# A change to a kernel

A Trainium2 kernel in raw Bass. Each change is traced through the code before it is run; then its result is given, and at the end why.

## The inputs

From the reference program:

~~~python
D_MODEL = 1024
BATCH = 1
SEQ = 512
DEPTH = 2
H_A = 8
D_A = 64
H_I = 4
D_I = 64
TOPK_MAX = 256
H_B = 4
D_B = 64
D_FF = 2816
CONV_W = 3
PLE_DIM = 256
ROPE_THETA = 10000.0
Q_BLOCK = 128
EPS = 1e-6
W_A = H_A * D_A
W_B = H_B * 2 * D_B
N_IN = W_A + D_A + D_A + H_I * D_I + D_I + H_I + 2 * (H_B * 2 * D_B) + W_B + 2 * D_MODEL
DEPTH_2 = 1
CHUNK = 64
N_PREV_CHUNKS = 8
BAND = (N_PREV_CHUNKS + 1) * CHUNK
HEAD_DIM = 64
N_HEADS_ATTN = 8
N_HEADS_RWKV = 8
D_ATTN = N_HEADS_ATTN * HEAD_DIM
D_RWKV = N_HEADS_RWKV * HEAD_DIM
REL_CLIP = 128
DECAY_LORA = 64
AAA_LORA = 64
MV_LORA = 32
GATE_LORA = 160
N_GROUPS = 4
EXPERTS_PER_GROUP = 8
N_EXPERTS = N_GROUPS * EXPERTS_PER_GROUP
TOP_K_IN_GROUP = 2
D_EXPERT = 256
D_PLE = 256
DEEPNORM_ALPHA = (2 * DEPTH_2) ** 0.25
DEEPNORM_BETA = (8 * DEPTH_2) ** -0.25
LN_EPS = 1e-5
GN_EPS = 64e-5
NEG_INF = -1e30
Q0 = 0
K0 = D_ATTN
V0 = 2 * D_ATTN
RW0 = 3 * D_ATTN
RW_COLS = 3 * D_RWKV + DECAY_LORA + AAA_LORA + GATE_LORA
def setup_inputs(seed=0):
    out = dict(first_inputs(seed))
    for name, value in second_inputs(seed + 1).items():
        if name != "x":
            out[name + "_2"] = value
    return out
def setup_inputs(seed=0):
    import zlib
    import numpy as np
    out = dict(_drawn_inputs(seed))
    spreads = {}
    factors = {'g_qa': 5.098,
     'g_ka': 5.593,
     'lam_q1': 2.971,
     'lam_k2': 2.721,
     'g_ple_norm': 3.547,
     'rel_bias_2': 44.139,
     'decay_up_2': 6.228,
     'aaa_base_2': 8.0,
     'k_k_2': 200.0,
     'k_a_2': 8.0,
     'r_k_2': 3.493,
     'gn_g_2': 30.923,
     'gn_b_2': 78.153,
     'router_grp_bias_2': 6.672,
     'router_exp_bias_2': 22.042}
    for name, (base, spread) in spreads.items():
        noise = np.random.default_rng([zlib.crc32(name.encode()), seed]).standard_normal(out[name].shape)
        drawn = base * np.exp(spread * noise) if base else spread * noise
        out[name] = __import__('jax').numpy.asarray(drawn.astype(out[name].dtype))
    for name, factor in factors.items():
        out[name] = (out[name] * factor).astype(out[name].dtype)
    return out
~~~

## The kernel

This version passes the check below. Parts that the changes do not touch are left out, as marked.

~~~python
import math
from contextlib import ExitStack
import numpy as np
import concourse.bass as bass
from concourse import mybir
F32 = mybir.dt.float32
F32R = mybir.dt.float32r
ALU = mybir.AluOpType
ACT = mybir.ActivationFunctionType
AX = mybir.AxisListType
T = 512
D = 1024
KT = 8
NEG = -1.0e30
GONE = -3.0e38
EPS = 1e-6
LN_EPS = 1e-5
GN_EPS = 64e-5
ALPHA = 2.0 ** 0.25
BLK = 2048
# ... lines 21 to 26 stand in the diff
    parts = {}
    out = []
    at = 0
    def put(name, a):
        nonlocal at
        a = np.asarray(a, np.float32).reshape(128, -1)
        parts[name] = (at, at + a.shape[1])
        at += a.shape[1]
        out.append(a)
    p = np.arange(128)
    put("ident", np.eye(128))
    put("ones", np.ones((128, 128)))
    put("blk", (p[:, None] // 64) == (p[None, :] // 64))
    swap = (p // 64) * 64 + (p % 64 + 32) % 64
    put("rot", (p[:, None] == swap[None, :]))
    inv = (np.float32(1) / np.power(np.float32(10000), np.arange(0, 64, 2, dtype=np.float32) / np.float32(64))).astype(np.float32)
    ang = (np.arange(T, dtype=np.float32)[:, None] * inv[None, :]).astype(np.float64).T
    cos, sin = np.cos(ang)[p % 32], np.sin(ang)[p % 32]
    put("cos", cos)
    put("sin", np.where((p % 64 < 32)[:, None], -sin, sin))
    x = np.arange(T)
# ... lines 48 to 80 left out
class Queue:
# ... lines 82 to 85 left out
    def w(self, *tickets):
        for t in tickets:
            if t is None:
                continue
            if isinstance(t, list):
                self.w(*t)
                continue
            sem, name, value = t
            if self.seen.get(name, 0) < value:
                self.engine.wait_ge(sem, value)
                self.seen[name] = value
    def inc(self, ins):
        self.count += 1
        ins.then_inc(self.sem, 1)
        return (self.sem, self.name, self.count)
    def last(self):
        return (self.sem, self.name, self.count) if self.count else None
# ... lines 103 to 105 left out
        self.free = []
class Pool:
    def __init__(self, aps):
        self.slots = [Slot(a) for a in aps]
    def get(self):
        assert self.slots, "no slot is free"
        return self.slots.pop(0)
    def put(self, slot, *tickets):
        slot.free = list(tickets)
        self.slots.append(slot)
def program(nc, A, out, sizes, cparts, stop=None, dbg=None):
# ... lines 117 to 119 left out
    with ctx:
# ... lines 121 to 125 left out
        P = Queue(pe, sem("s_pe"), "pe")
        V = Queue(dve, sem("s_dve"), "dve")
        S = Queue(act, sem("s_act"), "act")
        G = Queue(pool, sem("s_pool"), "pool")
        Y = Queue(sync, None, "sync")
        class Dma:
            def __init__(self, name):
                self.sem, self.name, self.n = sem(name), name, 0
            def start(self, queue, dst, src):
                self.n += 16
                queue.engine.dma_start(dst, src).then_inc(self.sem, 16)
                return (self.sem, self.name, self.n)
        hT = sb("hT", [128, KT, T])
        XH = sb("XH", [128, KT, T], F32R)
        XL = sb("XL", [128, KT, T], F32R)
        raw = sb("raw", [128, 2, BLK])
        wh = sb("wh", [128, 3, BLK], F32R)
        wl = sb("wl", [128, 3, BLK], F32R)
        cst = sb("cst", [128, n_const])
        sml = sb("sml", [128, n_small])
        NAR = 15120
        base = (nc.sbuf_base + 31) // 32 * 32
        ar = sb("arena", [128, NAR])
        rounded = nc.alloc_sbuf_tensor_at("arena_rounded", [128, NAR], F32R, offset=base)
# ... lines 150 to 155 stand in the diff
        xtok = nc.dram_tensor("xtok", (T, D), F32, kind="Internal").ap()
        ytok = nc.dram_tensor("ytok", (2 * T, D), F32, kind="Internal").ap()
        scr = sb("scr", [128, 9, T])
        tiny = sb("tiny", [128, 256])
        weight = tiny[:, 0:8]
        def C(name):
            a, b = cparts[name]
            return cst[:, a:b]
        def K(name, j=None):
            a, b = sp[name]
            return sml[:, a:b] if j is None else sml[:, a + j:a + j + 1]
        banks = Pool([ctx.enter_context(nc.psum_tensor(f"bank{i}", [128, T], F32))[:, :] for i in range(8)])
        scratch = Pool([scr[:, i, :] for i in range(9)])
        def everything():
            return [P.last(), V.last(), S.last(), G.last()]
        d_c, d_s, d_x = Dma("d_c"), Dma("d_s"), Dma("d_x")
        t_c = d_c.start(Y, cst[:, :], A["consts"])
        t_s = d_s.start(Y, sml[:, :], A["small"])
        t_x = d_x.start(Y, hT[:, :, :], A["xT"])
        for q in (P, V, S, G):
            q.w(t_c, t_s, t_x)
        d_raw = [Dma(f"d_raw{i}") for i in range(2)]
        class Stream:
# ... lines 179 to 185 left out
            def load(self):
# ... lines 187 to 189 left out
                if n >= 2:
                    Y.w(*self.split_t[n - 2])
                k = sizes[n]
                self.raw_t.append(d_raw[n % 2].start(Y, raw[:, n % 2, 0:k], A["W"][n, :, 0:k]))
# ... lines 194 to 210 left out
            def next(self, n_cols):
                n = self.used
                self.used += 1
                while self.split <= n:
                    self.cut()
                P.w(*self.split_t[n])
                k = sizes[n]
                return [x[:, n % 3, 0:k].rearrange("p (k n) -> p k n", n=n_cols) for x in (wh, wl)]
            def finished(self, ticket):
                self.done[self.used - 1] = ticket
                while self.split < self.used + 2:
                    if self.split >= len(sizes) or (self.split >= 3 and self.split - 3 not in self.done):
                        break
                    self.cut()
        stream = Stream()
        for _ in range(2):
            stream.load()
        bg = []
        def background(n):
            while n and bg:
                if next(bg[0], None) is None:
                    bg.pop(0)
                n -= 1
        later = []
        def settle(n):
            while n and later:
# ... lines 237 to 249 stand in the diff
            n = len(ks)
            for i, (k, xh, xl, *ready) in enumerate(ks):
                P.w(*(ready or [x_ready[k] if ks is xk else None]))
                a, z = first and i == 0, last and i == n - 1
                pe.matmul(ps, h[:, k, c0:c1], xh, start=a, stop=False)
                pe.matmul(ps, h[:, k, c0:c1], xl, start=False, stop=False)
                mm = pe.matmul(ps, l[:, k, c0:c1], xh, start=False, stop=z)
            return P.inc(mm)
        def linear(n_cols, ks, evac, step=3):
            w = stream.next(n_cols)
            got = []
            for i in range((n_cols + 127) // 128):
                m = min(128, n_cols - 128 * i)
                b = banks.get()
                P.w(*b.free)
                t = products(b.ap[0:m, :], w, None, ks, 128 * i, 128 * i + m, True, True)
                got.append((b, t))
            stream.finished(t)
            for i, (b, t) in enumerate(got):
                evac(i, b, t)
            settle(3)
            background(step)
        def natural(n_cols, evac):
            h, l = stream.next(n_cols)
            got = []
            for ti in range(4):
                b = banks.get()
                P.w(*b.free)
                tt = slice(128 * ti, 128 * ti + 128)
                for k in range(KT):
                    P.w(x_ready[k])
                    pe.matmul(b.ap[:, 0:n_cols], XH[:, k, tt], h[:, k, :], start=k == 0, stop=False)
                    pe.matmul(b.ap[:, 0:n_cols], XL[:, k, tt], h[:, k, :], start=False, stop=False)
                    mm = pe.matmul(b.ap[:, 0:n_cols], XH[:, k, tt], l[:, k, :], start=False, stop=k == KT - 1)
                got.append((b, P.inc(mm)))
            stream.finished(got[-1][1])
# ... lines 286 to 289 left out
        xk = [(k, XH[:, k, :], XL[:, k, :]) for k in range(KT)]
        x_ready = [None] * KT
        def tz(a, b=None):
            return tiny[:, a:a + 1] if b is None else tiny[:, a:b]
        cols = [0]
        def tiny4():
            cols[0] = (cols[0] + 1) % 16
            return 160 + 4 * cols[0]
        class Running:
            def __init__(self, square=True):
                self.square, self.acc, self.t = square, None, None
            def add(self, src, *ready):
                if self.acc is None:
# ... lines 303 to 362 left out
        def rms(gain, run):
# ... lines 364 to 371 left out
            for k in range(KT + 1):
                if k < KT:
# ... lines 374 to 380 left out
                if k:
                    u, tu_, th = us[k - 1]
                    V.w(tu_, th)
                    x_ready[k - 1] = V.inc(dve.tensor_tensor(XL[:, k - 1, :], u.ap, XH[:, k - 1, :].bitcast(F32),
                                                             ALU.subtract))
                    scratch.put(u, x_ready[k - 1], th)
            banks.put(b, tu)
            return fence
        def layer_norm(g, b_, j, run, split=True):
# ... lines 390 to 401 left out
            for k in range(KT):
# ... lines 403 to 407 left out
                for ti in range(4):
                    mm = pe.matmul(b2.ap[:, ti:ti + 1], s.ap[:, 128 * ti:128 * ti + 128], C("ones")[:, 0:1],
                                   start=k == 0 and ti == 0, stop=k == KT - 1,
# ... lines 411 to 418 left out
            for k in range(KT + 1):
                if k < KT:
# ... lines 421 to 431 left out
                if k:
                    u, tn_, th = us[k - 1]
                    if split:
                        V.w(tn_, th)
                        x_ready[k - 1] = V.inc(dve.tensor_tensor(XL[:, k - 1, :], hT[:, k - 1, :],
# ... lines 437 to 440 left out
        def rope(dst, t_dst, scale=None):
# ... lines 442 to 453 left out
            if scale is not None:
                sb_, ts = scale
                V.w(ts, t3)
# ... lines 457 to 459 left out
        class HeadNorm:
# ... lines 461 to 465 left out
            def add(self, dst, gain, b, t):
# ... lines 467 to 469 left out
                ts = S.inc(act.activation(s.ap, b.ap, ACT.Square))
                V.w(ts)
                td = V.inc(dve.tensor_scalar(dst, b.ap, K(gain, 0), None, ALU.mult))
                banks.put(b, ts, td)
                P.w(ts)
                a, _ = cparts["hsel"]
# ... lines 476 to 479 left out
            def close(self, put):
# ... lines 481 to 490 left out
                a, _ = cparts["hbr"]
# ... lines 492 to 549 left out
            t = P.inc(mm)
            scratch.put(o, t)
            yield True
            if finish:
                yield from finish(acc[0], t)
        def A_(off, n):
            return ar[:, off:off + n]
        def A3(off, k, n=T):
            return ar[:, off:off + k * n].rearrange("p (k n) -> p k n", n=n)
        def evac_add(n0, run=None):
            def f(i, b, t):
                V.w(t)
                t = V.inc(dve.tensor_tensor(hT[:, n0 + i, :], b.ap, hT[:, n0 + i, :], ALU.add))
                banks.put(b, t)
                if run:
                    run.add(hT[:, n0 + i, :], t)
            return f
        def dump(src, *tickets):
            d = Dma("d_dump")
# ... lines 569 to 590 stand in the diff
                for i in range(2):
                    for which, X in ((0, XA), (1, XB)):
                        b = banks.get()
                        P.w(*b.free)
                        t = products(b.ap, w, None, [(4 * which + k, X[0][:, k, :], X[1][:, k, :]) for k in range(4)],
                                     128 * i, 128 * i + 128, True, True)
                        done.append((i, which, b, t))
                stream.finished(t)
                for i, which, b, t in done:
                    s, ts = sg[which, i]
                    o = mixf[:, 2 * j + i, :]
                    V.w(t, ts)
                    if which == 0:
                        t0 = V.inc(dve.tensor_tensor(o, b.ap, s.ap, ALU.mult))
                        banks.put(b, t0)
                        scratch.put(s, t0)
                    else:
                        t1 = V.inc(dve.tensor_tensor(s.ap, b.ap, s.ap, ALU.mult))
                        banks.put(b, t1)
# ... lines 610 to 615 left out
            for k in range(KT):
                x_ready[k] = split_x(XH[:, k, :], XL[:, k, :], mixf[:, k, :], t2)
        def first_layer(li, run, run_out):
# ... lines 619 to 646 left out
                def f(b, t):
                    V.w(t)
                    td = V.inc(dve.tensor_copy(dst, b.ap))
                    banks.put(b, td)
                    def turn():
                        ready[name] = rope(dst, td)
                        yield True
                    later.append(turn())
                return f
            hk = HeadNorm(1)
            linear(256, xk, lambda i, b, t: keep(A_(KI, 512), "ki")(b, t) if i == 0 else keep(A_(QI, 512), "qi0")(b, t))
            linear(256, xk, lambda i, b, t: keep(A_(QI + 512, 512), "qi1")(b, t) if i == 0
# ... lines 659 to 712 left out
            for j in range(2):
                linear(256, xk, lambda i, b, t, j=j: hn.add(A_(QA + 512 * (2 * j + i), 512), f"gqa{li}", b, t), 8)
# ... lines 715 to 717 left out
            for j in range(2):
                linear(256, xk, lambda i, b, t, j=j: hn.add(A_(QB + 512 * (2 * j + i), 512), f"gqb{li}", b, t), 8)
            later.append(hn.close(tqb.__setitem__))
            hn = HeadNorm(4)
            for j in range(2):
                linear(256, xk, lambda i, b, t, j=j: hn.add(A_(KB + 512 * (2 * j + i), 512), f"gkb{li}", b, t), 8)
# ... lines 724 to 727 left out
                def f(ti, b, t):
                    V.w(t)
                    td = V.inc(dve.tensor_copy(vb[:, ti, c0:c0 + 256], b.ap[:, 0:256]))
                    banks.put(b, td)
                    tvb.append(td)
# ... lines 733 to 735 left out
            obh = arr_r[:, 0:2048].rearrange("p (k n) -> p k n", n=T)
            obl = arr_r[:, OBL:OBL + 2048].rearrange("p (k n) -> p k n", n=T)
# ... lines 738 to 742 left out
            last = {}
            def diff_head(ti, h, acc):
# ... lines 745 to 753 left out
                while two:
                    two = [g for g in two if next(g, None) is not None]
                    last["qk"] = P.last()
# ... lines 757 to 782 left out
                ts = S.inc(act.activation(s.ap, acc.ap, ACT.Copy))
                tq = S.inc(act.activation(q.ap, acc.ap, ACT.Square))
                banks.put(acc, tq)
                yield True
                b, t = total(q, tq)
                yield True
                r, t = inverse_root(b, t, 1.0 / 128, EPS)
                V.w(t, ts)
                t = V.inc(dve.scalar_tensor_tensor(out=s.ap, in0=s.ap, scalar=K(f"gsub{li}", 0), in1=r.ap,
                                                   op0=ALU.mult, op1=ALU.mult))
                scratch.put(r, t)
                V.w(t)
                t = V.inc(dve.tensor_scalar(s.ap, s.ap, 1.0 - lam_init, None, ALU.mult))
                yield True
                s3 = s.ap.rearrange("p (h n) -> p h n", h=4)
                tt = slice(128 * ti, 128 * ti + 128)
                last["ob"] = split_x(obh[:, :, tt], obl[:, :, tt], s3, t)
                scratch.put(s, last["ob"])
            jobs = []
# ... lines 802 to 808 stand in the diff
            S.w(last["qk"])
            V.w(last["qk"])
            P.w(ready["wv", 3])
            def keep_oa(ti):
                def f(acc, t):
                    a3 = acc.ap.rearrange("p (h n) -> p h n", h=4)
                    tt = slice(128 * ti, 128 * ti + 128)
                    last["oa"] = split_x(oah[:, :, tt], oal[:, :, tt], a3, t)
                    banks.put(acc, last["oa"])
                    yield True
                return f
            def out_of(h):
                r0 = 64 * (h % 2)
                return lambda b: b.ap[r0:r0 + 64, 128 * (h // 2):128 * (h // 2) + 128]
            jobs = []
            for ti in range(4):
                n = 128 * (ti + 1)
                mask = C("causal")[:, 512 - n:512] if ti == 0 else mb[:, ti, 0:n]
                acc = []
                for h in range(8):
                    r0 = 64 * (h % 2)
                    jobs.append(attend(A_(QA + 512 * (h // 2), 512)[r0:r0 + 64, 128 * ti:128 * ti + 128],
# ... lines 831 to 837 stand in the diff
            for j in range(4):
                linear(256, xk, evac_add(2 * j, run))
            if stop == f"mix{li}":
                return
            rms(f"gffn{li}", run)
            run = Running()
            f0 = 0
            for c in FCH:
                uh = arr_r[:, 0:4096].rearrange("p (k n) -> p k n", n=T)
                ul = arr_r[:, 4096:8192].rearrange("p (k n) -> p k n", n=T)
                fence = [P.last()]
                S.w(*fence)
                V.w(*fence)
                ready_u = {}
                for j in range(0, c, 2):
                    conv = {}
                    def evac_conv(which, j=j):
                        def f(i, b, t):
                            fi = f0 + j + i + 22 * which
                            s = scratch.get()
                            S.w(t, *s.free)
                            t0 = S.inc(act.activation(s.ap, b.ap, ACT.Identity, scale=K(f"cw2{li}", fi),
                                                      bias=K(f"cb{li}", fi)))
                            V.w(t0, t)
                            t1 = V.inc(dve.scalar_tensor_tensor(out=s.ap[:, 1:T], in0=b.ap[:, 0:T - 1],
                                                                scalar=K(f"cw1{li}", fi), in1=s.ap[:, 1:T],
                                                                op0=ALU.mult, op1=ALU.add))
                            V.w(t1)
                            t2 = V.inc(dve.scalar_tensor_tensor(out=s.ap[:, 2:T], in0=b.ap[:, 0:T - 2],
                                                                scalar=K(f"cw0{li}", fi), in1=s.ap[:, 2:T],
                                                                op0=ALU.mult, op1=ALU.add))
                            banks.put(b, t0, t2)
                            if which == 0:
                                S.w(t2)
                                t2 = S.inc(act.activation(s.ap, s.ap, ACT.Gelu_apprx_tanh))
                                conv[i] = (s, t2)
                            else:
                                g, tg = conv[i]
                                V.w(t2, tg)
                                t3 = V.inc(dve.tensor_tensor(s.ap, s.ap, g.ap, ALU.mult))
                                scratch.put(g, t3)
                                t4 = split_x(uh[:, j + i, :], ul[:, j + i, :], s.ap, t3)
                                scratch.put(s, t4)
                                ready_u[j + i] = t4
                        return f
                    linear(256, xk, evac_conv(0))
                    linear(256, xk, evac_conv(1))
                ku = [(k, uh[:, k, :], ul[:, k, :], ready_u[k]) for k in range(c)]
                for j in range(4):
                    linear(256, ku, evac_add(2 * j, run if c == FCH[-1] and f0 + c == 22 else None))
# ... lines 888 to 890 left out
            Y.w(*rms(f"gple{li}", run))
            pt = A3(0, 2)
            ph = arr_r[:, 1024:2048].rearrange("p (k n) -> p k n", n=T)
            pl = arr_r[:, 2048:3072].rearrange("p (k n) -> p k n", n=T)
            pp = A3(4096, 8)
            t = d_p.start(Y, pt, A["pT"][li])
# ... lines 897 to 900 left out
            for j in range(4):
                def f(i, b, t, j=j):
                    s = scratch.get()
                    S.w(t, *s.free)
                    ts = S.inc(act.activation(s.ap, b.ap, ACT.Sigmoid))
                    banks.put(b, ts)
                    V.w(ts)
                    t1 = V.inc(dve.tensor_tensor(s.ap, s.ap, pp[:, 2 * j + i, :], ALU.mult))
                    V.w(t1)
                    t1 = V.inc(dve.tensor_tensor(hT[:, 2 * j + i, :], hT[:, 2 * j + i, :], s.ap, ALU.add))
                    scratch.put(s, t1)
                    run_out.add(hT[:, 2 * j + i, :], t1)
                linear(256, xk, f)
        def embed(ph, pl, pp):
            w = stream.next(1024)
            for i in range(8):
# ... lines 917 to 920 left out
                if i == 7:
                    stream.finished(t)
# ... lines 923 to 927 left out
        d_p = Dma("d_p")
        run = Running()
        for k in range(KT):
# ... lines 931 to 945 left out
        for q in (V, S, P, Y):
# ... lines 947 to 949 left out
        d_b = Dma("d_b")
        t_b = d_b.start(Y, ar[:, BI:BI + 4096], A["bias"])
# ... lines 952 to 956 left out
        Y.w(*fence)
        t_hs = d_sp.start(Y, hsave, hT[:, :, :])
        rdy = {}
        def evac_to(dst, name):
            def f(i, b, t):
                S.w(t)
                rdy[name, i] = S.inc(act.activation(dst(i), b.ap, ACT.Copy))
                banks.put(b, rdy[name, i])
            return f
        for name, off in (("q", QO), ("k", KO)):
            for j in range(2):
                linear(256, xk, evac_to(lambda i, off=off, j=j: A_(off + 512 * (2 * j + i), 512), (name, j)))
        vn = A3(VO, 4)
        def evac_vn(c0):
            def f(ti, b, t):
                S.w(t)
                rdy["v"] = S.inc(act.activation(vn[:, ti, c0:c0 + 256], b.ap[:, 0:256], ACT.Copy))
                banks.put(b, rdy["v"])
# ... lines 975 to 980 left out
        last = {}
        def keep_ya(ti):
            def f(acc, t):
                S.w(t)
                last["ya"] = S.inc(act.activation(ya[:, :, 128 * ti:128 * ti + 128],
                                                  acc.ap.rearrange("p (h n) -> p h n", h=4), ACT.Copy))
                banks.put(acc, last["ya"])
                yield True
# ... lines 989 to 992 left out
        jobs = []
        for ti in range(4):
            n = 128 * (ti + 1)
            acc = []
            for h in range(8):
                r0 = 64 * (h % 2)
                j, i = divmod(h // 2, 2)
                jobs.append(attend(A_(QO + 512 * (h // 2), 512)[r0:r0 + 64, 128 * ti:128 * ti + 128],
# ... lines 1001 to 1004 left out
        units(jobs)
        Y.w(last["ya"])
        t_ys = d_sp2.start(Y, ysave, ya)
# ... lines 1008 to 1016 left out
        def mixed(dst, b, t, col, rows=128):
# ... lines 1018 to 1020 left out
            t1 = V.inc(dve.scalar_tensor_tensor(out=dst[:, 1:T], in0=b.ap[0:rows, 0:T - 1], scalar=K("mu", col)[0:rows, :],
                                                in1=dst[:, 1:T], op0=ALU.mult, op1=ALU.add))
            banks.put(b, t1)
            return t1
        def evac_lo(i, b, t):
# ... lines 1026 to 1029 left out
            else:
                t = mixed(GD[:, 0, :], b, t, 13)
                S.w(t)
                rdy["gd"] = S.inc(act.activation(GD[:, 0, :], GD[:, 0, :], ACT.Sigmoid))
        def evac_g1(i, b, t):
            t = mixed(GD[0:32, 1, :], b, t, 14, 32)
            S.w(t)
            rdy["gd"] = S.inc(act.activation(GD[0:32, 1, :], GD[0:32, 1, :], ACT.Sigmoid))
        linear(256, xk, evac_lo)
        linear(32, xk, evac_g1)
# ... lines 1040 to 1053 left out
        d_l = [Dma(f"d_l{i}") for i in range(2)]
        out_t = []
        def recurrence(j):
# ... lines 1057 to 1063 left out
            YT = Bt
# ... lines 1065 to 1070 left out
            Y.w(*lora.free)
            t_l = d_l[j % 2].start(Y, lora.ap[:, 0:384], A["lora"][j])
# ... lines 1073 to 1076 left out
            linear(256, xk, evac_rk)
            linear(128, xk, lambda i, b, t: rk.__setitem__(2, mixed(vT, b, t, 8 + j)))
            yield True
            def low_rank(r0, r1, dst, base):
# ... lines 1081 to 1085 left out
                t = S.inc(act.activation(dst, b.ap, ACT.Sigmoid, bias=K(base, j)))
# ... lines 1087 to 1113 left out
            ts = S.inc(act.activation(s.ap, kkT, ACT.Square))
            yield True
            b, t = total(s, ts, "blk")
# ... lines 1117 to 1275 left out
            for c in range(8):
# ... lines 1277 to 1325 left out
                for h in range(2):
                    hr = 64 * h
                    d = (slice(hr, hr + 64), slice(hr, hr + 64))
# ... lines 1329 to 1350 left out
            S.w(t, *s.free)
            ts = S.inc(act.activation(s.ap, YT, ACT.Square))
            yield True
            b, t = total(s, ts, "blk")
            yield True
            r, t = inverse_root(b, t, 1.0 / 64, GN_EPS)
            V.w(t)
            t = V.inc(dve.scalar_tensor_tensor(out=YT, in0=YT, scalar=K("gng", j), in1=r.ap, op0=ALU.mult, op1=ALU.mult))
            scratch.put(r, t)
            V.w(t)
            t = V.inc(dve.scalar_tensor_tensor(out=YT, in0=YT, scalar=K("gnb", j), in1=BV, op0=ALU.add, op1=ALU.add))
            b = banks.get()
            P.w(*b.free)
            pe.matmul(b.ap, lora.ap[:, 128:256], GD[:, 0, :], start=True, stop=False)
            tg = P.inc(pe.matmul(b.ap, lora.ap[0:32, 256:384], GD[0:32, 1, :], start=False, stop=True))
            scratch.put(lora, tg)
            yield True
            V.w(tg, t)
            t_yr = V.inc(dve.tensor_tensor(yr[:, j, :], b.ap, YT, ALU.mult))
# ... lines 1370 to 1382 stand in the diff
        t_yb = d_sp2.start(Y, ya, ysave)
        if stop in ("rwkv", "attn2"):
            V.w(t_yr, t_hr, t_yb)
            t = V.inc(dve.memset(hT[:, 0:4, :], 0.0))
            V.w(t)
            V.inc(dve.tensor_copy(hT[:, 0:4, :], ya))
            V.inc(dve.tensor_copy(hT[:, 4:8, :], yr))
            dump(hT[:, :, :])
            return
        fence = everything()
        for q in (V, S):
            q.w(*fence)
        XA = [arr_r[:, o:o + 2048].rearrange("p (k n) -> p k n", n=T) for o in (4096, 6144)]
        XB = [arr_r[:, o:o + 2048].rearrange("p (k n) -> p k n", n=T) for o in (8192, 10240)]
        t1 = split_x(XA[0], XA[1], ya, t_yb)
        V.w(t_hr)
        t2 = split_x(XB[0], XB[1], yr)
        gated_branches(XA, XB, [t1, t2], 0)
        run = Running(False)
        def evac_alpha(n0):
            def f(i, b, t):
                V.w(t)
                t = V.inc(dve.scalar_tensor_tensor(out=hT[:, n0 + i, :], in0=hT[:, n0 + i, :], scalar=ALPHA,
                                                   in1=b.ap, op0=ALU.mult, op1=ALU.add))
                banks.put(b, t)
                run.add(hT[:, n0 + i, :], t)
            return f
        for j in range(4):
            linear(256, xk, evac_alpha(2 * j))
# ... lines 1412 to 1424 left out
        d_m = Dma("d_m")
        Y.w(*fence)
        t_cm = d_m.start(Y, A_(MOEC, A["moec"].shape[1]), A["moec"])
# ... lines 1428 to 1431 left out
        for ti in range(4):
            for k in range(KT):
                mm = pe.matmul(b.ap[:, 36 * ti:36 * ti + 36], hT[:, k, 128 * ti:128 * ti + 128], wrt[:, k, :],
                               start=k == 0, stop=k == KT - 1)
        t = P.inc(mm)
        xn = A3(8192, 4, 1024)
        d_t = Dma("d_t")
        for ti in range(4):
# ... lines 1440 to 1449 left out
            Y.w(t1)
            t_tok = d_t.start(Y, xtok[128 * ti:128 * ti + 128, :], xn[:, ti, :])
# ... lines 1452 to 1456 left out
        banks.put(b, V.last())
# ... lines 1458 to 1469 left out
        S.w(V.last())
# ... lines 1471 to 1490 left out
        S.w(V.last())
# ... lines 1492 to 1499 left out
        before, count_to = cm[:, 0:128], cm[:, 128:256]
# ... lines 1501 to 1511 left out
        P.w(*b.free, *b2.free, V.last())
# ... lines 1513 to 1525 left out
        banks.put(b2, V.last())
        b2 = banks.get()
        P.w(*b2.free, V.last())
# ... lines 1529 to 1531 left out
        banks.put(b, V.last())
        V.w(t2)
        vv(dve.tensor_copy(basis, b2.ap[:, 0:64]))
        banks.put(b2, V.last())
# ... lines 1536 to 1539 left out
        P.w(*b.free, V.last())
# ... lines 1541 to 1543 left out
        banks.put(b, V.last())
        Y.w(V.last())
# ... lines 1546 to 1565 left out
        banks.put(b, V.last())
        vv(dve.tensor_copy(slots[:, 1, :], fidx))
        vv(dve.tensor_scalar(gidx_, fidx, 512.0, -512.0, ALU.is_ge, ALU.mult))
        vv(dve.tensor_tensor(gidx_, gidx_, fidx, ALU.add))
        vv(dve.tensor_copy(slots[:, 0, :], gidx_))
        assert len(scratch.slots) == 9
        fence = everything() + [t_tok]
        for q in (V, S, P, G, Y):
# ... lines 1574 to 1588 left out
        d_e = [Dma(f"d_e{i}") for i in range(4)]
        class Experts:
            def __init__(self):
                self.loaded = self.split = self.used = 0
                self.raw_t, self.split_t, self.done = [], [], []
                for _ in range(4):
                    self.load()
            def load(self):
# ... lines 1597 to 1599 left out
                if n >= 4:
                    Y.w(*self.split_t[2 * (n - 4)], *self.split_t[2 * (n - 4) + 1])
# ... lines 1602 to 1604 left out
                self.raw_t.append(d_e[n % 4].start(Y, A_(2048 * (n % 4), 2048), src))
# ... lines 1606 to 1623 left out
            def next(self, n_cols):
                n = self.used
                self.used += 1
                while self.split <= n:
                    self.cut()
                P.w(*self.split_t[n])
                s_ = n % 4
                return [x[:, 2 * s_:2 * s_ + 2, :].rearrange(flat).rearrange("p (k n) -> p k n", n=n_cols)
                        for x in (XH, XL)]
            def finished(self, ticket):
                self.done.append(ticket)
                while self.split < min(self.used + 3, 2 * len(order)):
                    self.cut()
        experts = Experts()
        d_g = [Dma(f"d_g{i}") for i in range(3)]
        d_y = [Dma(f"d_y{i}") for i in range(2)]
        t_gather, t_scatter, turned_t, xs_t, xs_read = {}, {}, {}, {}, {}
        def gather(i):
# ... lines 1642 to 1646 left out
            pool.indirect_dma_start(xe[i % 3], None, xtok, bass.IndirectOffsetOnAxis(ap=slots[:, 0, i:i + 1], axis=0),
                                    bounds_check=T - 1, oob_is_err=False).then_inc(d.sem, 16)
            t_gather[i] = (d.sem, d.name, d.n)
        def tokens(i):
# ... lines 1651 to 1662 left out
            for half, (b, t) in enumerate(two):
                src = b.ap.rearrange("p (k n) -> p k n", n=128)
                kk = slice(4 * half, 4 * half + 4)
# ... lines 1666 to 1668 left out
        def hidden(i):
            b = banks.get()
            P.w(*b.free, xs_t[i])
            xh, xl = xs[i % 2]
            for q in range(4):
                h, l = experts.next(512)
                for kk in range(2):
                    k = 2 * q + kk
                    pe.matmul(b.ap, xh[:, k, :], h[:, kk, :], start=k == 0, stop=False)
                    pe.matmul(b.ap, xl[:, k, :], h[:, kk, :], start=False, stop=False)
                    mm = pe.matmul(b.ap, xh[:, k, :], l[:, kk, :], start=False, stop=k == 7)
                t = P.inc(mm)
                experts.finished(t)
# ... lines 1682 to 1684 left out
            ts = S.inc(act.activation(s, b.ap[:, 0:256], ACT.Silu))
            V.w(ts)
# ... lines 1687 to 1698 left out
        def down(i):
            two = [banks.get(), banks.get()]
            P.w(*two[0].free, *two[1].free, hid_t["x"])
            for kt in range(2):
                h, l = experts.next(512)
# ... lines 1704 to 1709 left out
                experts.finished(t)
# ... lines 1711 to 1720 left out
            pool.indirect_dma_start(ytok, bass.IndirectOffsetOnAxis(ap=slots[:, 1, i:i + 1], axis=0), y_, None,
                                    bounds_check=2 * T - 1, oob_is_err=False).then_inc(d.sem, 16)
# ... lines 1723 to 1734 left out
        for q in (V, S, P, G, Y):
            q.w(*fence)
        y2 = [A3(4096 * c_, 4, 1024) for c_ in range(2)]
        d_r = [Dma(f"d_r{i}") for i in range(4)]
        got = []
        for ti in range(4):
            for c_ in range(2):
                r0 = T * c_ + 128 * ti
                t = d_r[ti].start(Y, y2[c_][:, ti, :], ytok[r0:r0 + 128, :])
            got.append(t)
        run = Running(False)
        eight = [banks.get() for _ in range(8)]
        for b in eight:
            P.w(*b.free)
        for ti in range(4):
# ... lines 1750 to 1755 left out
            for k in range(KT):
# ... lines 1757 to 1769 left out
        for q in (V, S, Y):
            q.w(*fence)
        pt = A3(0, 2)
        ph = arr_r[:, 1024:2048].rearrange("p (k n) -> p k n", n=T)
        pl = arr_r[:, 2048:3072].rearrange("p (k n) -> p k n", n=T)
        pp = A3(4096, 8)
        t = d_p.start(Y, pt, A["pT"][2])
# ... lines 1777 to 1781 left out
        for j in range(4):
            def f_e(i, b, t, j=j):
                s = scratch.get()
                S.w(t, *s.free)
                ts = S.inc(act.activation(s.ap, b.ap, ACT.Sigmoid))
                banks.put(b, ts)
                V.w(ts)
# ... lines 1789 to 1794 left out
            linear(256, xk, f_e)
        t = layer_norm("lng", "lnb", 16, run, split=False)
        Y.w(t)
        d_o = Dma("d_o")
        Y.w(d_o.start(Y, out, hT[:, :, :]))
def weight_blocks(W):
    blocks = []
    def cols(w, idx, k0=0, k1=None):
        w = w[128 * k0:(128 * k1 if k1 else None)]
        k = w.shape[0] // 128
        return w.reshape(k, 128, w.shape[1])[:, :, idx].transpose(1, 0, 2).reshape(128, -1)
    r = np.arange
    for i in range(2):
        w = W["w_in"][i]
        ka, ki = r(512, 576), r(896, 960)
        qa, qi, qb, kb, vb = r(0, 512), r(640, 896), r(964, 1476), r(1476, 1988), r(1988, 2500)
        blocks.append(cols(w, np.concatenate([ki, ki, qi[:128]])))
        blocks.append(cols(w, np.concatenate([qi[128:], ka, ka])))
        blocks.append(cols(w, np.concatenate([r(576, 640), r(960, 964)])))
        for c in (qa, qb, kb, vb):
            blocks += [cols(w, c[:256]), cols(w, c[256:])]
# ... lines 1816 to 1821 stand in the diff
        f0 = 0
        for c in FCH:
            for j in range(0, c, 2):
                s = r(128 * (f0 + j), 128 * (f0 + j) + 256)
                blocks += [cols(W["w_up"][i], s), cols(W["w_up"][i], 2816 + s)]
            for j in range(4):
                blocks.append(cols(W["w_down"][i], r(256 * j, 256 * j + 256), f0, f0 + c))
            f0 += c
        blocks.append(cols(W["w_ple_proj"][i], r(1024)))
        for j in range(4):
            blocks.append(cols(W["w_ple_gate"][i], r(256 * j, 256 * j + 256)))
    w = W["w_in_2"][0]
    for c in (r(0, 512), r(512, 1024), r(1024, 1536)):
        blocks += [cols(w, c[:256]), cols(w, c[256:])]
    RW = 1536
    blocks.append(cols(w, r(RW + 1536, RW + 1792)))
    blocks.append(cols(w, r(RW + 1792, RW + 1824)))
# ... lines 1839 to 1847 stand in the diff
    blocks.append(cols(W["ple_proj_2"][0], r(1024)))
    for j in range(4):
        blocks.append(cols(W["ple_gate_2"][0], r(256 * j, 256 * j + 256)))
    return blocks
def expert_weights(W):
    gu = np.concatenate([W["exp_gate_2"][0], W["exp_up_2"][0]], axis=2)
    gu = gu.reshape(32, 2, 4, 128, 512).transpose(0, 1, 3, 2, 4).reshape(32, 2, 128, BLK)
    dn = W["exp_down_2"][0].reshape(32, 2, 128, 1024).transpose(0, 2, 1, 3).reshape(32, 1, 128, BLK)
    return np.ascontiguousarray(np.concatenate([gu, dn], axis=1))
def slot_consts():
    p = np.arange(128)[:, None]
    x = np.arange(8)[None, :]
    upto = np.zeros((128, 64))
    e = np.arange(32)
    upto[0:32, 0:32] = e[:, None] < e[None, :]
    upto[0:32, 32:64] = e[:, None] <= e[None, :]
    parts = [p < np.arange(128)[None, :], np.arange(128)[None, :] + 0 * p, np.arange(NT)[None, :] + 0 * p,
             128 * x + p - 4096, upto, p]
    return np.concatenate([np.asarray(a, np.float32) for a in parts], axis=1)
def columns(v):
    return np.asarray(v).reshape(-1, 128).T
def lay_out(inp):
    W = {k: np.asarray(v) for k, v in inp.items()}
# ... lines 1871 to 1873 left out
    def put(name, a):
        x, y = parts[name]
        small[:, x:y] = a
    def twice(v):
        return np.concatenate([v, v])[:, None]
    for i in range(2):
# ... lines 1880 to 1883 left out
        a, _ = parts[f"lam{i}"]
# ... lines 1885 to 1893 left out
    a, _ = parts["mu"]
# ... lines 1895 to 1907 left out
    for j in range(4):
        c = slice(128 * j, 128 * j + 128)
# ... lines 1910 to 1916 left out
    tiles = {
# ... lines 1918 to 1921 left out
        "xT": np.ascontiguousarray(W["x"][0].T.reshape(8, 128, 512).transpose(1, 0, 2)),
        "pT": np.ascontiguousarray(p_all.transpose(0, 2, 1).reshape(3, 2, 128, 512).transpose(0, 2, 1, 3)),
    }
    blocks = weight_blocks(W)
    sizes = [b.shape[1] for b in blocks]
    big = np.zeros((len(blocks), 128, BLK), np.float32)
    for i, b in enumerate(blocks):
# ... lines 1929 to 1933 left out
def kernel(**inputs):
# ... lines 1935 to 1939 left out
    for name, a in tiles.items():
        arrays[f"in_{name}"] = a
        args[name] = nc.dram_tensor(f"in_{name}", a.shape, mybir.dt.from_np(a.dtype), kind="ExternalInput").ap()
    out = nc.dram_tensor("out_y", (128, 8, 512), F32, kind="ExternalOutput").ap()
# ... lines 1944 to 1946 left out
    return y.transpose(1, 0, 2).reshape(1024, 512).T.reshape(1, 512, 1024)
~~~

## The check

Each version is built for the chip and then run in the instruction-level simulator with its race detector on. The run must end, and the outputs must be finite and agree with the reference within bounds. A version can fail by a data race, a semaphore race, a deadlock, NaN or inf, wrong values, a read of memory that it has not written, or a refusal by the build. The simulator fills memory that was never written with NaN and refuses most reads of bytes that still belong to an earlier tile.

## Change 1, to the kernel above

~~~diff
--- before.py
+++ after.py
@@ -21,6 +21,7 @@
 FCH = [8, 8, 6]
 NT = 39
 LAG = 55
+GATE_STEPS = (1, 2)
 MOEC = 13624
 POOL_CUTS = (2, 5)
 def const_table():
@@ -150,6 +151,7 @@
         arr_r = rounded[:, :]
         slots = sb("slots", [128, 2, NT], mybir.dt.int32)
         owner = sb("owner", [1, 128], mybir.dt.int32)
+        gsave = nc.dram_tensor("gsave", (4, 2, 2, 128, T), F32, kind="Internal").ap()
         hsave = nc.dram_tensor("hsave", (128, KT, T), F32, kind="Internal").ap()
         ysave = nc.dram_tensor("ysave", (128, 4, T), F32, kind="Internal").ap()
         d_sp, d_sp2 = Dma("d_sp"), Dma("d_sp2")
@@ -237,13 +239,21 @@
                 if next(later[0], None) is None:
                     later.pop(0)
                 n -= 1
-        def units(jobs, every=1, fill=0):
+        def units(jobs, every=1, fill=0, beside=None, n=0):
             jobs, live, r = list(jobs), [], 0
             while jobs or live:
                 if jobs and r % every == 0:
                     live.append(jobs.pop(0))
                 r += 1
-                live = [g for g in live if next(g, None) is not None]
+                still, due = [], 0.0
+                for g in live:
+                    if next(g, None) is not None:
+                        still.append(g)
+                    due += n / len(live)
+                    while due >= 1 and beside:
+                        next(beside, None)
+                        due -= 1
+                live = still
                 background(fill)
         def products(ps, w, x, ks, c0, c1, first, last):
             h, l = w
@@ -569,22 +579,60 @@
             Y.w(*everything())
             t = d.start(Y, out, src)
             Y.w(t)
+        d_gw = [Dma(f"d_gw{i}") for i in range(4)]
+        d_gr = [Dma(f"d_gr{i}") for i in range(8)]
+        n_gate = [0]
+        gate_t = [None] * 4
+        def gates(js):
+            for j in js:
+                for which in range(2):
+                    h, l = stream.next(256)
+                    for i in range(2):
+                        while len(banks.slots) < 2:
+                            yield True
+                        b = banks.get()
+                        P.w(*b.free)
+                        c = slice(128 * i, 128 * i + 128)
+                        for k, xh, xl in xk:
+                            P.w(x_ready[k])
+                            pe.matmul(b.ap, h[:, k, c], xh, start=k == 0, stop=False)
+                            pe.matmul(b.ap, h[:, k, c], xl, start=False, stop=False)
+                            mm = pe.matmul(b.ap, l[:, k, c], xh, start=False, stop=k == KT - 1)
+                            if k % 2 and k < KT - 1:
+                                yield True
+                        t = P.inc(mm)
+                        if i:
+                            stream.finished(t)
+                        while len(scratch.slots) < 2:
+                            yield True
+                        s = scratch.get()
+                        S.w(t, *s.free)
+                        ts = S.inc(act.activation(s.ap, b.ap, ACT.Sigmoid))
+                        banks.put(b, ts)
+                        n = n_gate[0] % 4
+                        n_gate[0] += 1
+                        Y.w(ts, gate_t[n])
+                        gate_t[n] = d_gw[n].start(Y, gsave[j, which, i], s.ap)
+                        scratch.put(s, gate_t[n])
+                        yield True
         def gated_branches(XA, XB, t_in, c0):
             mixf = A3(c0, 8)
             fence = everything()
             V.w(*fence)
+            Y.w(*gate_t)
+            ahead = {}
+            def fetch(j):
+                Y.w(V.last())
+                for which in range(2):
+                    for i in range(2):
+                        s = scratch.get()
+                        Y.w(*s.free)
+                        ahead[j, which, i] = (s, d_gr[4 * (j % 2) + 2 * which + i].start(Y, s.ap, gsave[j, which, i]))
+            fetch(0)
             for j in range(4):
-                sg = {}
-                def gate(which):
-                    def f(i, b, t):
-                        s = scratch.get()
-                        S.w(t, *s.free)
-                        ts = S.inc(act.activation(s.ap, b.ap, ACT.Sigmoid))
-                        banks.put(b, ts)
-                        sg[which, i] = (s, ts)
-                    return f
-                linear(256, xk, gate(0))
-                linear(256, xk, gate(1))
+                if j < 3:
+                    fetch(j + 1)
+                sg = {(which, i): ahead[j, which, i] for which in range(2) for i in range(2)}
                 w = stream.next(256)
                 P.w(*t_in)
                 done = []
@@ -802,7 +850,8 @@
             for ti in range(4):
                 acc = []
                 jobs += [diff_head(ti, h, acc) for h in range(4)]
-            units(jobs, every=2, fill=4)
+            beside = gates(range(4))
+            units(jobs, every=2, fill=4, beside=beside, n=GATE_STEPS[0])
             background(1000)
             oah = arr_r[:, QB:QB + 2048].rearrange("p (k n) -> p k n", n=T)
             oal = arr_r[:, KB:KB + 2048].rearrange("p (k n) -> p k n", n=T)
@@ -831,7 +880,9 @@
                                        A_(KA, 512)[r0:r0 + 64, 0:n], lambda j: wv[:, j, 0:64], mask, ti,
                                        [tqa[h // 2], ready["ka"], t_mask[ti]], acc, out_of(h), h == 0,
                                        keep_oa(ti) if h == 7 else None))
-            units(jobs)
+            units(jobs, beside=beside, n=GATE_STEPS[1])
+            for _ in beside:
+                pass
             t_oa, t_ob = last["oa"], last["ob"]
             gated_branches((oah, oal), (obh, obl), [t_oa, t_ob], 4096)
             run = Running()
@@ -1370,13 +1421,25 @@
             banks.put(b, t_yr)
             freed[j % 2] = everything()
             out_t.append(t_yr)
-        waiting, live, since = [recurrence(j) for j in range(4)], [], 0
+        waiting, live, since, beside = [recurrence(j) for j in range(4)], [], 0, iter(())
         while waiting or live:
             if waiting and len(live) < 2 and (not live or since >= LAG):
+                for _ in beside:
+                    pass
                 live.append(waiting.pop(0))
+                next(live[-1])
+                beside = gates([3 - len(waiting)])
                 since = 0
             since += 1
-            live = [g for g in live if next(g, None) is not None]
+            still = []
+            for g in live:
+                if next(g, None) is not None:
+                    still.append(g)
+                if since % 2:
+                    next(beside, None)
+            live = still
+        for _ in beside:
+            pass
         t_yr = out_t
         Y.w(*everything())
         t_hr = d_sp.start(Y, hT[:, :, :], hsave)
@@ -1816,6 +1879,8 @@
         for j in range(4):
             s = r(256 * j, 256 * j + 256)
             blocks += [cols(w, 2500 + s), cols(w, 3524 + s)]
+        for j in range(4):
+            s = r(256 * j, 256 * j + 256)
             blocks.append(np.concatenate([cols(W["w_branch_a"][i], s), cols(W["w_branch_b"][i], s)], axis=1))
         for j in range(4):
             blocks.append(cols(W["w_out"][i], r(256 * j, 256 * j + 256)))
@@ -1839,9 +1904,10 @@
     for j in range(4):
         s = r(RW + 128 * j, RW + 128 * j + 128)
         blocks += [cols(w, np.concatenate([s, 512 + s])), cols(w, 1024 + s)]
+        s = r(256 * j, 256 * j + 256)
+        blocks += [cols(w, 3360 + s), cols(w, 4384 + s)]
     for j in range(4):
         s = r(256 * j, 256 * j + 256)
-        blocks += [cols(w, 3360 + s), cols(w, 4384 + s)]
         blocks.append(np.concatenate([cols(W["w_branch_attn_2"][0], s), cols(W["w_branch_rwkv_2"][0], s)], axis=1))
     for j in range(4):
         blocks.append(cols(W["w_out_2"][0], r(256 * j, 256 * j + 256)))
~~~

### Trace

1. Hunks in order.
 - `GATE_STEPS = (1, 2)`: two integers.
 - `gsave`: DRAM (4,2,2,128,512) fp32.
 - `units`: gains `beside` and `n`, and advances a side generator between jobs.
 - `d_gw` (4 semaphores), `d_gr` (8) and `gates`: weight blocks, one PSUM bank, one scratch slot, a store to `gsave`.
 - `gated_branches`: gate linears removed; `fetch` reads `gsave` into four scratch slots per j.
 - First layers: `gates(range(4))` beside both `units` calls, then a drain.
 - Recurrence: first step taken at launch, then `gates([j])`.
 - `weight_blocks`: two reorderings.

2. Does the first layers' block order still match? The blocks after `vb` are now 2500+0, 3524+0, 2500+256, 3524+256, and so on to j=3, then four branch blocks, then `w_out`. `gates` takes j=0 which=0, j=0 which=1, through j=3 which=1: eight `stream.next(256)` calls. No `linear` is printed between the first `units` call and the drain, and the drain finishes before `gated_branches` takes its four blocks. The orders agree.

3. Second model: blocks per j are r/k, v, 3360+256j, 4384+256j. At the first launch `waiting.pop(0)` leaves 3, and `next(live[-1])` runs recurrence 0 through `linear(256, ...)` and `linear(128, ...)` to the printed `yield True`. Then `gates([3 - 3])` is j=0. The next launch first drains the old `beside`, so gate blocks 0 are consumed before recurrence 1 calls `stream.next`. The last launch leaves 0 waiting and gives j=3, drained after the loop. The offsets 3360 and 4384 are unchanged. Lines 1057 to 1063, 1065 to 1070 and 1073 to 1076 are left out; the first printed yield follows both linears.

4. Can `finished` mark the wrong block? `self.done[self.used - 1] = ticket` needs no other `next` between. Within `gates`, i=0 and i=1 share one block and `finished` comes at i=1. The attention jobs' printed code takes no block, and a recurrence takes its blocks only in the first step, after the drain. With block n finished, used=n+1 and splitting proceeds through n+2; that cut needs n-1, already done. The three weight slots hold.

5. PSUM in `gates`: it takes a bank only with at least two free, leaving one. The first matmul has `start=k == 0`, others accumulate. Yields fall after k=1, 3 and 5, so other matmuls interleave. Do their start flags clear this group's bits? The Trainium skill's PSUM page limits the clear to the bank being written, and each live group has its own bank. `S.w(t, ...)` precedes the sigmoid, and `banks.put(b, ts)` makes the next matmul wait. Whether attention or two recurrences ever need all eight banks while a gate holds one rests on lines left out; the printed guard leaves one bank over.

6. Scratch in `gates`: get, sigmoid, store and put occur in one step with no yield, so the pool count seen by others is unchanged. The slot returns with `gate_t[n]`, a DMA ticket. A printed later user issues `S.w(t, *s.free)` or `Y.w(*lora.free)`, so it cannot overwrite the source before the store ends.

7. Store semaphores: n runs 0,1,2,3,0. First store on `d_gw[0]` targets 16. The fifth does `Y.w(ts, gate_t[0])`, waiting for 16 before issuing 32. Only one DMA per semaphore is in flight. The DMA page's warning about two DMAs filling one count does not apply. The sixteenth store leaves all four at 64 after one layer.

8. DRAM read after write: could `fetch` read `gsave` before it lands? `Y.w(*gate_t)` waits for the newest count on each of four semaphores, and each implies the earlier ones. This precedes `fetch(0)`. All 16 pages [j, which, i] are written in each layer before the read. Same queue order is not relied on.

9. DRAM write after read in the next layer: the branch products wait on the fetched ticket through `V.w(t, ts)`. The later V results feed XH/XL, `x_ready`, P, then S's `ts`, and Y waits on `ts` before storing. The chain orders overwrite after read.

10. `fetch` trips. fetch(0) takes 4 slots on `d_gr[0..3]`; at j=0 fetch(1) takes 4 on `d_gr[4..7]`: 8 of 9. j=0 consumes four: which=0 puts `s` after t0, and which=1 returns in lines 610 to 615. At j=1 fetch(2) reuses `d_gr[0..3]`. `Y.w(V.last())` includes instructions that followed V's waits on count 16, so 32 cannot be mixed with it. At j=2 fetch(3) does likewise with 4..7; j=3 fetches none. Each destination also has `Y.w(*s.free)`. Are eight slots free at entry? Jobs are drained by `units`, `run` is created after the branches, and each recurrence puts `lora` back. Nothing printed holds more than one slot.

11. Are XH/XL still the right activations? The old gate linears read `xk` after attention or recurrence, so the contents last beyond the new earlier reads. The overwrite by `split_x(..., t2)` follows branch products issued later on P; the TensorE page says matmuls complete in program order. Gates waits `x_ready[k]` itself.

12. The removed linears also ran `settle(3)` and `background`. `background(1000)` remains after first attention. Attention inputs such as `tqa` and `ready["ka"]` are needed before the jobs, so their deferred turns must already have run.

13. Can the driver hang? Every wait uses a ticket issued earlier in Python order, so no cross-queue cycle forms. `for _ in beside` ends if two banks and two scratch slots are free. After `units` they are. In the recurrence each gate block set takes about 16 advances, and 55 rounds give 28 odd rounds, so the mid-run drain is normally empty. In `units`, `due` with n=1 advances about once a round; exhausted iterators return None.

14. Operands are legal: SBUF scratch to DRAM and back on SP, fp32 both sides, [128,512]. The skill's SBUF and PSUM rules are respected; twelve semaphores are small against the 256 on the core, of which some are reserved. SBUF does not grow.

15. Forecast: the riskiest new access is the read of `gsave` in `fetch(0)`, closed by `Y.w(*gate_t)`. The remaining doubt is peak bank use in lines left out. No fault follows from the printed code, so a pass is expected.

Verdict before the run: it passes the check (chance of passing: 80 in 100).

### Result

The version passed the check.

## Why change 1 passed

A near version failed with a semaphore race:

~~~text
SemaphoreRace: SP (I-3484) increments semaphore 115:d_gr0 from 16 to 32 and is not ordered after DVE (I-3467)'s wait for it >= 16, which can be met by SP (I-3393) (incremented it to 16) and also by this update: on hardware the wait may pass after either.
~~~

From that version to this one:

~~~diff
--- before.py
+++ after.py
@@ -623,4 +623,5 @@
             ahead = {}
             def fetch(j):
+                Y.w(V.last())
                 for which in range(2):
                     for i in range(2):
~~~

The easiest place to break is the reuse of the `d_gr` semaphores. `fetch` picks `4 * (j % 2) + 2 * which + i`, so `fetch(2)` increments the semaphores that `fetch(0)` used, from 16 to 32. DVE waits for 16 through `V.w(t, ts)`. The message points at the rule: an increment that an earlier wait did not count must be ordered after that wait or after the increments that the wait counted, and here it is ordered after neither.

`Y.w(V.last())` gives the order after the wait. At j=1 the last DVE ticket follows the j=0 products, which DVE issued after their waits on 16. SP waits for it before starting the next loads.

The near version differs only in lacking this line, and its message names SP taking `d_gr0` from 16 to 32 against DVE's wait. `Y.w(*s.free)` is no substitute. With nine slots, two fetches hold eight, so the first slot of `fetch(2)` is likely the ninth, whose old tickets say nothing about the j=0 wait.

The DRAM path is closed separately: `Y.w(*gate_t)` waits for the newest store on each `d_gw` before `fetch(0)` reads `gsave`. The simulator pass covers this program; no chip run is shown.

The trace in hindsight. Two remarks are too wide. Step 5 says each live group has its own bank, yet `out_of(h)` places the eight heads of one `ti` in one accumulator bank; what matters is that the gate's bank is shared with none of them. Step 10 says nothing printed holds more than one slot, yet the end of a `diff_head` job holds `s` and `r` together; both are put back before `gated_branches` begins. Step 10 decided it: it ran fetch(2) and fetch(3) onto the reused semaphores and closed them with `Y.w(V.last())`, the line the near version lacks. It did not show why `Y.w(*s.free)` alone fails. Steps 7 and 8 close the stores and the `gsave` read.

The slot return in step 10, the first recurrence yield in step 3, peak bank use in step 5 and the attention inputs in step 12 rested on left-out lines or inference. The result settles them for this build and simulation: no pool ran empty, block order gave right values, and no deadlock appeared.

To carry over. When prefetch loads alternate between sets of DMA semaphores, check that, before each semaphore is incremented again, the issuing queue waits for an instruction after the consumer's earlier wait or for the increments that this wait counted. A wait on the destination slot's own free tickets may concern a different slot's history.
